# A change to a kernel

A Trainium2 kernel in raw Bass. Each change is traced through the code before it is run; then its result is given, and at the end why.

## The inputs

From the reference program:

~~~python
D_MODEL = 1024
BATCH = 1
SEQ = 512
DEPTH = 1
GRID_W = 64
Q_BLOCK = 128
ROPE_THETA = 10000.0
EPS = 1e-6
H_A = 8
QK_NOPE = 64
QK_ROPE = 32
V_DIM_A = 64
Q_LORA = 256
KV_LORA = 128
H_B = 8
KV_B = 2
HD_B = 64
D_FF = 4 * D_MODEL
PLE_DIM = 256
IN_SPLITS = [Q_LORA, KV_LORA + QK_ROPE, H_B * HD_B, KV_B * HD_B, KV_B * HD_B, D_MODEL, D_MODEL]
D_IN = sum(IN_SPLITS)
DEPTH_2 = 2
N_A_LAYERS = DEPTH_2 // 2
N_B_LAYERS = DEPTH_2 - N_A_LAYERS
GDN_HEADS = 8
GDN_DK = 128
GDN_DV = 128
GDN_QK_WIDTH = GDN_HEADS * GDN_DK
GDN_V_WIDTH = GDN_HEADS * GDN_DV
GDN_CONV = 4
GDN_CHUNK = 64
GDN_IN_WIDTH = 2 * GDN_QK_WIDTH + 2 * GDN_V_WIDTH + 2 * GDN_HEADS
FOX_HEADS = 16
FOX_HD = 64
FOX_WIDTH = FOX_HEADS * FOX_HD
FOX_QBLOCK = 128
KV_WIDTH = 2 * FOX_WIDTH + FOX_HEADS
D_FF_2 = int(math.ceil(8 * D_MODEL / 3 / 256) * 256)
RMS_EPS = 1e-6
_drawn_inputs = setup_inputs
def setup_inputs(seed=0):
    out = dict(first_inputs(seed))
    for name, value in second_inputs(seed + 1).items():
        if name != "x":
            out[name + "_2"] = value
    return out
def setup_inputs(seed=0):
    import zlib
    import numpy as np
    out = dict(_drawn_inputs(seed))
    spreads = {}
    factors = {'g_mix': 4.895, 'g_qa': 8.0, 'g_kva': 5.612, 'g_qn': 8.0, 'g_kn': 8.0, 'g_ple': 25.83}
    for name, (base, spread) in spreads.items():
        noise = np.random.default_rng([zlib.crc32(name.encode()), seed]).standard_normal(out[name].shape)
        drawn = base * np.exp(spread * noise) if base else spread * noise
        out[name] = __import__('jax').numpy.asarray(drawn.astype(out[name].dtype))
    for name, factor in factors.items():
        out[name] = (out[name] * factor).astype(out[name].dtype)
    return out
~~~

## The kernel

This version passes the check below. Parts that the changes do not touch are left out, as marked.

~~~python
import math
import numpy as np
P = 128
T = 512
TT = T // P
D = 1024
DT = D // P
EPS = 1e-6
GRID_W = 64
ROPE_THETA = 10000.0
HEADS = 8
NOPE, ROPE, DV_A = 64, 32, 64
# ... lines 13 to 27 left out
SOLVE = 32
# ... lines 29 to 88 left out
class Stage:
# ... lines 90 to 93 left out
    def sem(self, name):
        s = self.stack.enter_context(self.nc.semaphore(f"{self.label}_{name}"))
        self.sems.append(s)
        return s
# ... lines 98 to 129 left out
        self.products = enter(nc.semaphore("products_done"))
# ... lines 131 to 136 left out
        self.total = n
        self.width, self.tiles_before, tiles = [], [0], 0
        for _, segments in plan:
# ... lines 140 to 302 left out
def build_program(nc, w, plan, constants, tables, out):
# ... lines 304 to 320 left out
    with ctx:
        weights = Weights(nc, enter, plan, w["weights"])
# ... lines 323 to 327 left out
        psum = enter(nc.psum_tensor("psum", [P, 8, T], f32))
# ... lines 329 to 358 left out
        def front(gates, split, q_a, k_a, v_a, qk_b, v_b):
# ... lines 360 to 379 left out
            with stage("front", 152) as s:
# ... lines 381 to 391 left out
                swapped, scaled, turned_scaled, in_place = [s.sem(n) for n in ("swapped", "scaled", "turned_scaled", "in_place")]
# ... lines 393 to 399 left out
                with nc.Block() as block:
                    @block.sync
                    def _(sp):
                        weights.load(sp, 0)
                        sp.dma_start(gains[:], w["gains"]).then_inc(gains_in, 16)
                        for n in range(4):
                            sp.dma_start(x[:, 2 * n:2 * n + 2, :], w["x"][:, 2 * n:2 * n + 2, :]).then_inc(x_in[n], 16)
                        sp.dma_start(const[:], constants[:, 0:N_SMALL_CONST]).then_inc(const_in, 16)
                        weights.load(sp, 1)
                        sp.dma_start(table[:], tables.rearrange("n p t -> p n t")).then_inc(table_in, 16)
                        sp.dma_start(conv[:], w["conv"]).then_inc(conv_in, 16)
                        weights.load_for(sp, "mixer_in")
                        weights.load_for(sp, "latent_up")
                        weights.load_for(sp, "gates")
                    @block.tensor
                    def _(pe):
# ... lines 416 to 520 left out
                    def _(act):
# ... lines 522 to 574 left out
                    def _(pool):
                        pool.wait_ge(weights.products, weights.tiles_before[latent_chunk + 1])
                        pool.wait_ge(in_place, 1)
                        for h in range(HEADS):
                            nc.gpsimd.tensor_copy(k_a[NOPE:DQ_A, h, :], k_pe[NOPE:DQ_A, :])
                        for h in range(HEADS):
                            tile, buffer, _, _ = jobs[1 + h // 4]
                            rows = slice(h % 4 * ROPE, (h % 4 + 1) * ROPE)
                            if h % 4 == 0:
                                pool.wait_ge(scaled, 2 + h // 4)
                                pool.wait_ge(turned_scaled, 2 + h // 4)
                            nc.gpsimd.tensor_tensor(out=q_a[NOPE:DQ_A, h, :], in0=tile[rows], in1=buffer[rows], op=ALU.add)
                    @block.vector
                    def _(dve):
# ... lines 589 to 698 left out
        def attention(label, pairs, out_split, forget=False, prob=None, decayed=None, at=None):
# ... lines 700 to 702 left out
            with stage(label, at) as s:
# ... lines 704 to 722 left out
                with nc.Block() as block:
                    @block.tensor
                    def _(pe):
# ... lines 726 to 775 left out
                    def _(dve):
                        def maximum(step):
                            if step >= len(steps):
                                return
                            pair, qt = steps[step]
                            n = keys(qt)
                            for head in range(2):
                                u = 2 * step + head
                                dve.wait_ge(scored, u + 1)
                                if forget:
                                    if u == 0:
                                        pair.wait_decay(dve)
                                    if u >= 4:
                                        dve.wait_ge(exp_ready, u - 3)
                                    nc.vector.tensor_tensor_reduce(
                                        out=decayed[:, u % 4, 0:n], in0=psum[:, u % 4, 0:n], in1=pair.decay(head, n), scale=-1.0,
                                        scalar=3.0e38, op0=ALU.add, op1=ALU.min, accum_out=small[:, 0, u:u + 1]).then_inc(max_ready, 1)
                                else:
                                    nc.vector.tensor_reduce(small[:, 0, u:u + 1], psum[:, u % 4, 0:n], AX.X, ALU.max,
                                                            negate=True).then_inc(max_ready, 1)
                        def finish(step):
                            pair, qt = steps[step]
                            if qt == last_of_pair:
                                dve.wait_ge(high_ready, step // TT + 1)
                                nc.vector.tensor_tensor(out=out_split[:, 1, pair.out, :], in0=psum[:, result_bank(step), :],
                                                        in1=out_split[:, 0, pair.out, :].bitcast(f32),
                                                        op=ALU.subtract).then_inc(stored, 1)
                        maximum(0)
                        maximum(1)
                        for step in range(len(steps)):
                            dve.wait_ge(exp_ready, 2 * step + 2)
                            nc.vector.reciprocal(small[:, 2, 2 * step:2 * step + 2],
                                                 small[:, 1, 2 * step:2 * step + 2]).then_inc(inverted, 1)
                            n = keys(steps[step][1])
                            dve.wait_ge(inverted, step + 1)
                            for u in (2 * step, 2 * step + 1):
                                nc.vector.tensor_scalar(prob_tiles[:, u % 6, 0:n], prob_tiles[:, u % 6, 0:n], small[:, 2, u:u + 1], None,
                                                        ALU.mult).then_inc(normed, 1)
                            maximum(step + 2)
                            if step >= 2:
                                finish(step - 2)
                        finish(len(steps) - 1)
                    @block.scalar
                    def _(act):
                        if forget:
                            nc.scalar.copy(identity_16[:], identity).then_inc(bias_ready, 1)
                            nc.scalar.copy(bias_16[:], constant("causal_bias")).then_inc(bias_ready, 1)
                        def exponent(step):
                            if step >= len(steps):
                                return
                            pair, qt = steps[step]
                            n = keys(qt)
                            for head in range(2):
                                u = 2 * step + head
                                act.wait_ge(max_ready, u + 1)
                                if u >= 6:
                                    act.wait_ge(turned, u - 5)
                                source = decayed[:, u % 4, 0:n] if forget else psum[:, u % 4, 0:n]
                                nc.scalar.activation(prob_tiles[:, u % 6, 0:n], source, ACT.Exp, bias=small[:, 0, u:u + 1],
                                                     scale=-1.0 if forget else 1.0,
                                                     accum_out=small[:, 1, u:u + 1]).then_inc(exp_ready, 1)
                        def finish(step):
                            pair, qt = steps[step]
                            if qt == last_of_pair:
                                act.wait_ge(attended, step + 1)
                                nc.scalar.copy(out_split[:, 0, pair.out, :], psum[:, result_bank(step), :]).then_inc(high_ready, 1)
                        exponent(0)
                        for step in range(len(steps)):
                            exponent(step + 1)
                            if step >= 2:
                                finish(step - 2)
                            n = keys(steps[step][1])
                            for u in (2 * step, 2 * step + 1):
                                act.wait_ge(turned, u + 1)
                                if step >= 3:
                                    act.wait_ge(attended, step - 2)
                                nc.scalar.copy(prob_t[:, u % 6, 0:n], psum[:, 4 + u % 2, 0:n]).then_inc(turned_act, 1)
                        finish(len(steps) - 1)
# ... lines 854 to 1071 left out
        class Mlp:
# ... lines 1073 to 1091 left out
            def tensor(self, pe):
# ... lines 1093 to 1121 left out
                pe.wait_ge(self.before.added, 6)
# ... lines 1123 to 1134 left out
            def scalar(self, act):
                weights.split_high(act, Chunk(self.start + 2))
                for half in range(2):
                    for i in range(self.half_tiles):
# ... lines 1139 to 1142 left out
                        if n >= 2:
                            act.wait_ge(self.squared, n - 1)
                        nc.scalar.activation(self.relu[:, i % 2, :], psum[:, self.bank_of(half, i), :], ACT.Relu).then_inc(self.rectified, 1)
                        act.wait_ge(self.squared, n + 1)
# ... lines 1147 to 1154 left out
                for m in range(DT):
                    act.wait_ge(self.added, DT + m + 1)
# ... lines 1157 to 1162 left out
            def vector(self, dve):
                def scale(half, m):
                    n = DT * half + m
                    dve.wait_ge(weights.products, weights.tiles_before[self.down_chunk(half, self.half_chunks - 1)] + m + 1)
                    if n >= 2:
                        dve.wait_ge(self.added, n - 1)
                    nc.vector.tensor_tensor(out=self.scaled[:, m % 2, :], in0=psum[:, self.out_bank[m], :], in1=self.entry.factor[:],
                                            op=ALU.mult).then_inc(self.read, 1)
                def add(half, m):
                    dve.wait_ge(self.read, DT * half + m + 1)
                    nc.vector.tensor_tensor(out=x[:, m, :], in0=self.scaled[:, m % 2, :], in1=x[:, m, :],
                                            op=ALU.add).then_inc(self.added, 1)
# ... lines 1175 to 1177 left out
                for half in range(2):
                    for i in range(self.half_tiles):
# ... lines 1180 to 1183 left out
                        nc.vector.tensor_tensor(out=self.square[:, i % 2, :], in0=self.relu[:, i % 2, :], in1=self.relu[:, i % 2, :],
                                                op=ALU.mult).then_inc(self.squared, 1)
# ... lines 1186 to 1211 left out
        class Embedding:
            def __init__(self, s, p_tiles, p_split, kept):
                self.p_tiles, self.p_split, self.kept, self.start = p_tiles, p_split, kept, weights.start["ple"]
                self.p_in, self.high_ready, self.low_ready, self.read = [s.sem(f"p_{n}") for n in ("in", "high_ready", "low_ready", "read")]
# ... lines 1216 to 1239 left out
        class PleGate:
            def __init__(self, s, entry, embedding, following, rings):
# ... lines 1242 to 1245 left out
                self.read, self.tanh_ready, self.gated_ready, self.added = [
                    s.sem(f"ple_{n}") for n in ("read", "tanh_ready", "gated_ready", "added")]
# ... lines 1248 to 1267 left out
            def scalar(self, act):
# ... lines 1269 to 1274 left out
                for t in range(DT + 1):
# ... lines 1276 to 1280 left out
                    if 1 <= t < DT:
                        act.wait_ge(self.added, t)
# ... lines 1283 to 1286 left out
                act.wait_ge(self.added, DT)
                self.following.square(act, DT - 1)
                self.following.first_high(act, DT - 1)
            def vector(self, dve):
# ... lines 1291 to 1294 left out
                for t in range(DT + 2):
# ... lines 1296 to 1303 left out
                    if 1 <= t <= DT:
                        dve.wait_ge(self.tanh_ready, t)
                        if t >= 3:
                            dve.wait_ge(self.added, t - 2)
# ... lines 1308 to 1311 left out
                        nc.vector.tensor_tensor(out=x[:, t - 1, :], in0=x[:, t - 1, :], in1=self.gated[:, (t - 1) % 2, :],
                                                op=ALU.add).then_inc(self.added, 1)
# ... lines 1314 to 1318 left out
        class FinalEntry:
            sum_bank, factor_bank, residual_bank = 6, 7, 6
            def __init__(self, s, first_split, split, scratch, residual_factor):
# ... lines 1322 to 1326 left out
                (self.gains_ready, self.first_high_done, self.first_low_done, self.squared, self.gain_squared, self.accumulated,
                 self.gain_accumulated, self.summed, self.steps, self.rooted, self.inverted, self.spread, self.factor_ready,
                 self.residual_spread, self.residual_ready, self.scaled, self.high_done, self.low_done) = [s.sem(f"final_{n}") for n in (
# ... lines 1330 to 1348 left out
            def square(self, act, t):
# ... lines 1350 to 1352 left out
                nc.scalar.activation(square_sum[:] if t == 0 else self.squares[:, t % 2, :], x[:, t, :], ACT.Square).then_inc(self.squared, 1)
                nc.scalar.activation(self.gain_sum if t == 0 else self.gain_squares[:, t % 2, :], x[:, t, :], ACT.Square,
                                     scale=gain("g_final", t)).then_inc(self.gain_squared, 1)
            def accumulate(self, dve, t):
                if t == 0:
                    return
                dve.wait_ge(self.squared, t + 1)
# ... lines 1360 to 1377 left out
            def factors(self, dve):
                mean, inverse, ratio, under_root, inverted = (self.stat[:, 0, :], self.stat[:, 2, :], self.stat[:, 3, :],
                                                              self.stat[:, 0:2, :], self.stat[:, 6:8, :])
                dve.wait_ge(self.summed, 1)
                nc.vector.tensor_scalar(mean, psum[:, self.sum_bank, 0:TT], 1.0 / D, EPS, ALU.mult, ALU.add).then_inc(self.steps, 1)
                dve.wait_ge(self.steps, 1)
                nc.vector.reciprocal(inverse, mean).then_inc(self.steps, 1)
# ... lines 1385 to 1390 left out
                dve.wait_ge(self.rooted, 1)
                nc.vector.reciprocal(inverted, self.stat[:, 4:6, :]).then_inc(self.inverted, 1)
            def roots(self, act):
                act.wait_ge(self.steps, 4)
                nc.scalar.activation(self.stat[:, 4:6, :], self.stat[:, 0:2, :], ACT.Sqrt).then_inc(self.rooted, 1)
            def spread_factors(self, pe):
                pe.wait_ge(self.inverted, 1)
# ... lines 1398 to 1412 left out
            def high(self, act, t):
                act.wait_ge(self.scaled, t + 1)
                nc.scalar.copy(self.split[:, 0, t, :], self.ring[:, t % 4, :]).then_inc(self.high_done, 1)
            def operand(self, dve):
                dve.wait_ge(self.factor_ready, 1)
                for t in range(DT + 1):
                    if t < DT:
                        nc.vector.scalar_tensor_tensor(out=self.ring[:, t % 4, :], in0=x[:, t, :], scalar=self.gains[:, t:t + 1],
                                                       in1=self.factor, op0=ALU.mult, op1=ALU.mult).then_inc(self.scaled, 1)
# ... lines 1422 to 1430 left out
        class Closing:
            def __init__(self, s, prefix, gain_after, out_bank, last_tiles, ring, factor, following,
                         next_chunk, next_squares, floor=None):
# ... lines 1434 to 1438 left out
                (self.squared, self.accumulated, self.saved, self.summed, self.mean, self.root, self.inverted) = [
                    s.sem(f"{prefix}_{n}") for n in (
                        "squared", "accumulated", "saved", "result_summed", "result_mean", "result_root", "result_inverted")]
                (self.spread, self.factor_copied, self.scaled_ready) = [
                    s.sem(f"{prefix}_{n}") for n in ("result_spread", "factor_copied", "scaled_ready")]
                self.added, self.next_squared, self.next_summed, self.part_summed, self.part_mean = [
                    s.sem(f"{prefix}_{n}") for n in ("added", "next_squared", "next_summed", "part_summed", "part_mean")]
            def tensor(self, pe):
# ... lines 1447 to 1452 left out
                pe.wait_ge(self.squared, DT)
# ... lines 1454 to 1457 left out
                pe.wait_ge(self.inverted, 1)
# ... lines 1459 to 1463 left out
            def load_roots(self, act):
                nc.scalar.activation(self.stat[:, 3, 0:1], ones, ACT.Sqrt)
            def square(self, act, m):
                act.wait_ge(weights.products, self.last_tiles + m + 1)
# ... lines 1468 to 1470 left out
                nc.scalar.activation(target, psum[:, self.out_bank[m], :], ACT.Square).then_inc(self.squared, 1)
# ... lines 1472 to 1474 left out
            def scalar(self, act):
                act.wait_ge(self.mean, 1)
                nc.scalar.activation(self.stat[:, 1, :], self.stat[:, 0, :], ACT.Sqrt).then_inc(self.root, 1)
                act.wait_ge(self.scaled_ready, 1)
                nc.scalar.copy(self.factor[:], psum[:, self.out_bank[1], :]).then_inc(self.factor_copied, 1)
                for m in range(DT):
                    act.wait_ge(self.added, m + 1)
# ... lines 1482 to 1484 left out
            def accumulate(self, dve, m):
                dve.wait_ge(self.squared, m + 1)
# ... lines 1487 to 1490 left out
            def factors(self, dve):
# ... lines 1492 to 1494 left out
                if self.floor is None:
                    nc.vector.tensor_scalar(stat[:, 0, :], part, 1.0 / D, EPS, ALU.mult, ALU.add).then_inc(self.part_mean, 1)
                else:
                    nc.vector.scalar_tensor_tensor(out=stat[:, 0, :], in0=part, scalar=1.0 / D, in1=self.floor,
# ... lines 1499 to 1501 left out
                nc.vector.scalar_tensor_tensor(out=stat[:, 0, :], in0=psum[:, self.out_bank[1], 0:TT], scalar=1.0 / D, in1=stat[:, 0, :],
                                               op0=ALU.mult, op1=ALU.add).then_inc(self.mean, 1)
                dve.wait_ge(self.root, 1)
                nc.vector.reciprocal(stat[:, 2, :], stat[:, 1, :]).then_inc(self.inverted, 1)
            def scale(self, dve, m):
                target = self.scaled[:, m % 4, :]
# ... lines 1508 to 1519 left out
            def add(self, dve, m, added):
                dve.wait_ge(self.scaled_ready, m + 1)
                nc.vector.tensor_tensor(out=x[:, m, :], in0=x[:, m, :], in1=self.scaled[:, m % 4, :], op=ALU.add).then_inc(added, 1)
            def vector(self, dve):
                self.factors(dve)
                for m in range(DT):
                    self.scale(dve, m)
                    if m >= 2:
                        self.entry.low(dve, m - 2)
                    self.add(dve, m, self.added)
                for m in (DT - 2, DT - 1):
                    self.entry.low(dve, m)
                for m in range(1, DT):
                    dve.wait_ge(self.next_squared, m + 1)
                    if m >= 2:
                        dve.wait_ge(self.next_summed, m - 1)
                    nc.vector.tensor_tensor(out=square_sum[:], in0=square_sum[:], in1=self.next_squares[:, m, :],
                                            op=ALU.add).then_inc(self.next_summed, 1)
        class TokenClosing:
            def __init__(self, s, banks, last_tiles, floor, turned_x, end_gain, results, junk):
# ... lines 1540 to 1549 stand in the diff
                for m in range(DT):
                    last = nc.tensor.transpose(psum[:, 6 + m // 4, m % 4 * P:(m % 4 + 1) * P], x[:, m, j * P:(j + 1) * P], identity)
                last.then_inc(self.x_turned, 1)
            def keep_x(self, act, j):
                act.wait_ge(self.x_turned, j + 1)
                nc.scalar.copy(self.turned_x[:, j, :].rearrange("p (b c) -> p b c", b=2), psum[:, 6:8, :]).then_inc(self.x_kept, 1)
            def load_gain(self, sp, tiles):
                sp.wait_ge(weights.products, tiles)
                sp.dma_start(self.end_gain[:], w["end_gain"]).then_inc(self.gain_in, 16)
# ... lines 1559 to 1565 stand in the diff
                nc.scalar.activation(self.stat[:, 4, 0:1], ones, ACT.Sqrt)
# ... lines 1567 to 1573 stand in the diff
                        act.wait_ge(weights.products, self.last_tiles + n + 1)
                        if n >= 2:
                            act.wait_ge(self.squared, n - 1)
                        nc.scalar.activation(self.junk[:, half, :], psum[:, self.banks[n], :], ACT.Square,
                                             accum_out=self.stat[:, 0, n:n + 1]).then_inc(self.squared, 1)
# ... lines 1579 to 1615 stand in the diff
                self.split, self.closing, self.before, self.chunks = split, closing, before, DT // 2
            def sync(self, sp):
                weights.load_for(sp, self.label)
            def tensor(self, pe):
                start, split, before, out_bank = self.start, self.split, self.before, self.closing.out_bank
                def free(bank):
                    if before is not None:
                        before.wait_bank(pe, bank)
                    return bank
                pe.wait_ge(weights.low_ready, start + 1)
                high, low = weights.parts(Chunk(start), DT)
                for k in range(DT):
                    if before is not None:
                        before.wait_tile(pe, k)
                    for m in range(2):
                        sl = slice(m * P, (m + 1) * P)
                        last = product(psum[:, free(out_bank[m]) if k == 0 else out_bank[m], :], (high[:, k, sl], low[:, k, sl]),
                                       (split[:, 0, k, :], split[:, 1, k, :]), k == 0, k == DT - 1)
# ... lines 1634 to 1639 left out
                self.closing.tensor(pe)
            def scalar(self, act):
                weights.split_high(act, Chunk(self.start + 1))
                self.closing.load_roots(act)
                for c in range(self.chunks):
                    self.closing.square(act, 2 * c)
                    self.closing.square(act, 2 * c + 1)
                    if c + 2 <= self.chunks:
                        weights.split_high(act, Chunk(self.start + c + 2))
                    if c + 2 == self.chunks:
                        weights.split_high(act, Chunk(self.closing.next_chunk))
                self.closing.scalar(act)
            def vector(self, dve):
                weights.split_low_vector(dve, self.start + 1)
                for c in range(self.chunks):
                    for m in (2 * c, 2 * c + 1):
                        if 1 <= m < DT - 1:
                            self.closing.accumulate(dve, m)
                    if c + 2 <= self.chunks:
                        weights.split_low_vector(dve, self.start + c + 2)
                    if c + 2 == self.chunks:
                        weights.split_low_vector(dve, self.closing.next_chunk)
                self.closing.vector(dve)
        class GatedFeedForward:
            def __init__(self, s, label, entry, before, closing, hidden, ring):
                self.label, self.start, self.entry, self.before, self.closing = label, weights.start[label], entry, before, closing
                self.f_tiles, self.down_chunks = D_FF2 // P, D_FF2 // 256
                self.hidden, self.by_tokens = hidden, isinstance(closing, TokenClosing)
                self.gate, self.tanh, self.gated, self.inner = [ring[:, at:at + 2, :] for at in (0, 2, 4, 6)]
                (self.gate_ready, self.tanh_ready, self.gated_ready, self.inner_ready, self.high_ready, self.hidden_ready) = [
                    s.sem(f"{label}_{n}") for n in (
# ... lines 1671 to 1677 left out
            def tensor(self, pe):
                start, f_tiles, split, bank_of, hidden = self.start, self.f_tiles, self.entry.split, self.bank_of, self.hidden
                self.entry.first_chunks(pe, start, (0, 1, 2, 3))
                self.entry.sum_squares(pe, self.before.next_summed)
# ... lines 1682 to 1685 left out
                for f in range(3, f_tiles):
# ... lines 1687 to 1691 left out
                    if self.by_tokens and f in self.turns:
                        if f == 4:
                            pe.wait_ge(self.before.added, DT)
                            pe.wait_ge(self.entry.factor_ready, 1)
                        self.closing.turn_x(pe, self.turns.index(f))
                for c in range(self.down_chunks):
# ... lines 1698 to 1700 left out
                    for m in range(DT):
                        if c == 0:
                            if m < 2:
                                pe.wait_ge(self.entry.factor_ready, 1)
                                if self.by_tokens:
                                    pe.wait_ge(self.closing.x_kept, TT)
                            else:
                                pe.wait_ge((self.gate_ready, self.inner_ready)[m % 2], f_tiles - 3 + m // 2)
                        for k in range(2):
                            first, end = c == k == 0, c == self.down_chunks - 1 and k == 1
                            if self.by_tokens:
                                j, half = m // 2, m % 2
                                token, sl = slice(j * P, (j + 1) * P), slice(half * T, (half + 1) * T)
                                last = product(psum[:, self.closing.banks[m], :], [hidden[:, n, 2 * c + k, token] for n in range(2)],
# ... lines 1715 to 1747 left out
            def vector(self, dve):
# ... lines 1749 to 1751 left out
                dve.wait_ge(entry.mean, 1)
# ... lines 1753 to 1792 left out
        def gdn_project(ahead_of, split, qkv, z2, lower, columns, scratch, kept, spare, inverses):
# ... lines 1794 to 1812 left out
            with stage("gdn_in", 133) as s:
# ... lines 1814 to 1828 left out
                (bank_free, tap_done, convolved, tanh_ready, activated, z_read, squared, rows_summed, rows_logged, logs_turned, selector_ready, consts_in, col_dve, col_act, col_pe,
                 rows_written, diff_ready, diff_exp, kk_done, lower_ready, solver_in, made, taken, eye_in, rows_at) = [s.sem(n) for n in (
# ... lines 1831 to 1833 left out
                grown_in = [s.sem(f"grown_in_{n}") for n in range(2)]
                blocks_out, written, zeroed = s.sem("blocks_out"), s.sem("written"), s.sem("zeroed")
                ba_ready, ba_turned, first_scaled = s.sem("ba_ready"), s.sem("ba_turned"), s.sem("first_scaled")
# ... lines 1837 to 1848 left out
                with nc.Block() as block:
                    @block.sync
                    def _(sp_):
# ... lines 1852 to 1904 left out
                    def _(pe):
                        def row_sums(side):
                            pe.wait_ge(squared, GH * (side + 1))
# ... lines 1908 to 2006 left out
                    def _(act):
# ... lines 2008 to 2020 left out
                        for o in range(n_tiles):
# ... lines 2022 to 2033 left out
                            if 1 <= o <= GH or GH + 5 <= o < 2 * GH + 5:
                                i = o - 1 if o <= GH else o - 5
                                act.wait_ge(activated, i + 1)
                                nc.scalar.activation(squares_of(i), qkv[:, order[i], :], ACT.Square).then_inc(squared, 1)
# ... lines 2038 to 2065 left out
                    def _(pool):
                        nc.gpsimd.memset(selector[:], 0.0).then_inc(selector_ready, 1)
                        nc.gpsimd.memset(log_floor[:, 0:1], 4.0 * EPS)
                        nc.gpsimd.memset(log_floor[:, 1:2], 4.0 * EPS * P)
                        pool.wait_ge(selector_ready, 1)
                        nc.gpsimd.memset(selector[:, 31:32], 1.0).then_inc(selector_ready, 1)
                        pool.wait_ge(lower_ready, 2 * TT)
                        pool.wait_ge(logs_turned, 2)
                        pool.wait_ge(col_act, 7)
                        pool.wait_ge(rows_out, 16)
                        nc.gpsimd.memset(inverse[:], 0.0).then_inc(zeroed, 1)
                        nc.gpsimd.memset(inverse_t[:, 1:TT, :, :], 0.0).then_inc(zeroed, 1)
                        pool.wait_ge(taken, SOLVE - 1)
                        nc.gpsimd.memset(inverse_t[:, 0, :, :], 0.0).then_inc(zeroed, 1)
                    @block.vector
                    def _(dve):
# ... lines 2082 to 2110 left out
                        def solve(j):
# ... lines 2112 to 2118 left out
                            rest, done = SOLVE - 1 - j, j + 1
# ... lines 2120 to 2225 left out
        class GdnChain:
            def __init__(self, s, qkv, z2, lower, columns, kept, spare, inverses, split):
                NH = TT * GH
                to_rows, _, _, _, inverse_in, rows_out = kept
# ... lines 2230 to 2423 left out
                def gpsimd(pool):
                    for n in range(1, TT):
                        pool.wait_ge(growth_ready, n)
                        wait_job(pool, ("qk", n, 1))
                        nc.gpsimd.tensor_tensor(out=qkv[:, 0:GH, n * P:(n + 1) * P], in0=qkv[:, 0:GH, n * P:(n + 1) * P], in1=growth[:],
                                                op=ALU.mult).then_inc(qg_ready, 1)
# ... lines 2430 to 2507 left out
                def vector(dve):
# ... lines 2509 to 2580 left out
                    def sums(n):
                        at = slice(n * GH, (n + 1) * GH)
                        for half in range(2):
                            heads = slice(4 * half, 4 * half + 4)
                            dve.wait_ge(squared, 2 * n + half + 1)
# ... lines 2586 to 2588 left out
                        nc.vector.tensor_scalar(stat[:, 1, at], stat[:, 0, at], 1.0 / P, EPS, ALU.mult, ALU.add).then_inc(mean, 1)
                    def gate(n):
                        dve.wait_ge(root, n + 1)
                        at = slice(n * GH, (n + 1) * GH)
                        nc.vector.reciprocal(stat[:, 3, at], stat[:, 2, at]).then_inc(inverted, 1)
                        dve.wait_ge(inverted, n + 1)
# ... lines 2595 to 2600 left out
                    def last_sum(half):
# ... lines 2602 to 2604 left out
                        dve.wait_ge(squared, 2 * n + half + 1)
                        nc.vector.tensor_reduce(stat[:, 0, at], squares[:, heads, :], AX.X, ALU.add).then_inc(summed, 1)
                        dve.wait_ge(summed, 2 * n + half + 1)
                        nc.vector.tensor_scalar(stat[:, 1, at], stat[:, 0, at], 1.0 / P, EPS, ALU.mult, ALU.add).then_inc(mean, 1)
                    def last_gate(half):
# ... lines 2610 to 2612 left out
                        nc.vector.reciprocal(stat[:, 3, at], stat[:, 2, at]).then_inc(inverted, 1)
                        dve.wait_ge(inverted, n + half + 1)
# ... lines 2615 to 2668 left out
        class ForgetIn:
            def __init__(self, s, entry, before, query_gain, query_split, keys, queries, values, minus_c, minus_c_in, rows):
# ... lines 2671 to 2675 left out
                self.kept = nc.dram_tensor("minus_c_rows", (FOX_HEADS, T), f32, kind="Internal").ap()
                (self.query_high, self.query_low, self.evicted, self.values_read, self.bias_in, self.gated, self.step,
                 self.exp_ready, self.ln_ready, self.written) = [s.sem(n) for n in (
# ... lines 2679 to 2830 left out
        turned_x, end_gain = place("turned_x", 0, [P, TT, D]), place("end_gain", 32, [P, D])
# ... lines 2832 to 2869 left out
        kept = [nc.dram_tensor(name, shape, f32, kind="Internal").ap() for name, shape in (
            ("gdn_rows", (2, TT * GH, P)), ("gdn_blocks", (4, TT, GH, SOLVE, SOLVE)),
            ("gdn_inverse", (4, TT, GH, SOLVE, SOLVE)), ("gdn_inverse_t", (4, TT, GH, SOLVE, SOLVE)))]
        kept.append(enter(nc.semaphore("gdn_inverse_in")))
        kept.append(enter(nc.semaphore("gdn_rows_out")))
        minus_c_in = enter(nc.semaphore("minus_c_loaded"))
        gdn_project(ahead_of, split, qkv, z2, lower, columns, scratch, kept, spare, (inverse, inverse_t))
        def feed_forward_entry(s, layer):
            return NextEntry(s, f"ffn{layer}", lambda t: gain("pre_ffn_norm_2", layer * DT + t), split, factor, 6, 7)
        def projection(s, label, layer, entry, operand, before=None):
            closing = Closing(s, label, lambda t: gain("post_mix_norm_2", layer * DT + t), tuple(range(DT)),
                              weights.tiles_before[weights.start[label]], ring, factor, following=entry,
                              next_chunk=weights.start[f"ffn{layer}"] + 1, next_squares=late)
            return Projection(s, label, operand, closing, before)
        def feed_forward(s, layer, entry, before, following=None, next_chunk=None, next_squares=None):
            label = f"ffn{layer}"
            banks, last_tiles = (6, 7, 2, 3, 4, 5, 0, 1), weights.tiles_before[weights.end(label) - 1]
            if following is None:
                closing = TokenClosing(s, banks, last_tiles, entry.stat[:, 3, :], turned_x, end_gain, end_results, end_junk)
            else:
                closing = Closing(s, label, lambda t: gain("post_ffn_norm_2", layer * DT + t), banks, last_tiles, ring, factor,
                                  following, next_chunk, next_squares, entry.stat[:, 3, :])
            return GatedFeedForward(s, label, entry, before, closing, hidden, ring)
# ... lines 2893 to 2896 left out
        with stage("mixed", 154) as s:
# ... lines 2898 to 2901 left out
            ffn = feed_forward(s, 0, ffn_entry, mix_out.closing, fox_entry, weights.start["fox_in"] + 1, keys)
            fox_in = ForgetIn(s, fox_entry, ffn.closing, lambda t: gain("pre_mix_norm_2", DT + t), query_split, keys,
                              queries, values, minus_c, minus_c_in, ring)
            with nc.Block() as block:
                @block.tensor
                def _(pe):
                    chain.tensor(pe)
                    mix_out.tensor(pe)
                    ffn.tensor(pe)
                    fox_in.tensor(pe)
                @block.sync
                def _(sp):
                    chain.sync(sp)
                    mix_out.sync(sp)
                    ffn.sync(sp)
                    fox_in.sync(sp)
                @block.gpsimd
                def _(pool):
                    chain.gpsimd(pool)
                @block.scalar
                def _(act):
                    chain.scalar(act)
                    mix_out.scalar(act)
                    ffn.scalar(act)
                    fox_in.scalar(act)
                @block.vector
                def _(dve):
                    chain.vector(dve)
                    mix_out.vector(dve)
                    ffn.vector(dve)
                    fox_in.vector(dve)
        attention("fox", [ForgetPair(n, queries, keys, values, minus_c, minus_c_in) for n in range(FOX_HEADS // 2)],
                  split, forget=True, prob=ring[:, 0:6, :], decayed=decayed, at=0)
        with stage("last", 154) as s:
            ffn_entry = feed_forward_entry(s, 1)
            fox_out = projection(s, "fox_out", 1, ffn_entry, split)
            ffn = feed_forward(s, 1, ffn_entry, fox_out.closing)
            with nc.Block() as block:
                @block.sync
                def _(sp):
                    fox_out.sync(sp)
                    ffn.sync(sp)
                    ffn.closing.load_gain(sp, weights.tiles_before[ffn.start + ffn.f_tiles])
                    ffn.closing.store(sp)
                @block.tensor
                def _(pe):
                    fox_out.tensor(pe)
                    ffn.tensor(pe)
                @block.scalar
# ... lines 2951 to 2959 stand in the diff
                    ffn.vector(dve)
def kernel(**inputs):
    import concourse.bacc as bacc
    from concourse import mybir
    from concourse.bass_utils import run_bass_kernel_spmd
    nc = bacc.Bacc("TRN2", target_bir_lowering=False, num_devices=1, dynamic_dma_scratch_size=1024)
    inputs = {name: np.asarray(value) for name, value in inputs.items()}
    packed, plan = pack_weights(weight_plan(inputs))
    laid_out = {
        "x": feature_tiles(inputs["x"][0]),
        "p": feature_tiles(inputs["p"][0, 0]),
        "gains": gain_columns(inputs),
        "conv": np.ascontiguousarray(inputs["gdn_conv_2"][0].reshape(N_CONV, P).T),
        "weights": packed,
        "head_rows": np.tile(np.stack([inputs["gdn_a_log_2"][0], inputs["gdn_dt_bias_2"][0]])[None], (P, 1, 1)),
        "gate_gain": np.tile(inputs["gdn_out_norm_2"].reshape(1, P), (P, 1)),
        "end_gain": np.tile(inputs["post_ffn_norm_2"].reshape(2, 1, D)[1], (P, 1)),
# ... lines 2977 to 2987 left out
    out = nc.dram_tensor("out", (TT, P, D), mybir.dt.float32, kind="ExternalOutput").ap()
    build_program(nc, handles, plan, constants, tables, out)
    result = run_bass_kernel_spmd(nc, [arrays], core_ids=[0])
    return np.asarray(result.results[0]["out"]).reshape(1, T, D)
~~~

## The check

Each version is built for the chip and then run in the instruction-level simulator with its race detector on. The run must end, and the outputs must be finite and agree with the reference within bounds. A version can fail by a data race, a semaphore race, a deadlock, NaN or inf, wrong values, a read of memory that it has not written, or a refusal by the build. The simulator fills memory that was never written with NaN and refuses most reads of bytes that still belong to an earlier tile. The race detector takes semaphore waits and drains, with what follows from them, as order. Queue order serves between TensorE's matmuls and transposes, except in the row-tile case below; on another engine it does not order a compute instruction's write after an earlier compute instruction's read, whatever the distance. It also counts as data races, when nothing orders them, two engines on one PSUM bank and 32-partition quadrant, reads included; two matmuls from different row tiles of one tiling mode into one bank and quadrant; and two Pool instructions in which different Q7 cores both read or both write the same 16 partitions, the cores being counted from each operand's start partition. A wait on an engine's compute instruction covers its earlier compute instructions. Most reads of SBUF or PSUM bytes last written under another tensor's name are refused, padding included.

## Change 1, to the kernel above

~~~diff
--- before.py
+++ after.py
@@ -1540,10 +1540,9 @@
                 self.banks, self.last_tiles, self.floor = banks, last_tiles, floor
                 self.turned_x, self.end_gain, self.results, self.junk = turned_x, end_gain, results, junk
                 self.stat = s.sbuf("end_stat", [P, 5, 2 * TT], f32)
-                (self.gain_in, self.x_turned, self.x_kept, self.squared, self.total, self.mean, self.rooted, self.inverted, self.scaled,
-                 self.first_added, self.second_added, self.stored) = [s.sem("end_" + n) for n in (
-                    "gain_in", "x_turned", "x_kept", "squared", "total", "mean", "rooted", "inverted", "scaled", "first_added",
-                    "second_added", "stored")]
+                (self.gain_in, self.x_turned, self.x_kept, self.squared, self.half_mean, self.mean, self.rooted, self.inverted,
+                 self.scaled, self.added, self.stored) = [s.sem("end_" + n) for n in (
+                    "gain_in", "x_turned", "x_kept", "squared", "half_mean", "mean", "rooted", "inverted", "scaled", "added", "stored")]
             def turn_x(self, pe, j):
                 if j >= 1:
                     pe.wait_ge(self.x_kept, j)
@@ -1559,7 +1558,7 @@
             def store(self, sp):
                 for j in range(TT):
                     for half in range(2):
-                        sp.wait_ge((self.first_added, self.second_added)[half], j + 1)
+                        sp.wait_ge(self.added, 2 * j + half + 1)
                         sp.dma_start(out[j, :, half * T:(half + 1) * T], self.results[:, 2 * j + half, :]).then_inc(self.stored, 16)
                 sp.wait_ge(self.stored, 16 * 2 * TT)
             def load_roots(self, act):
@@ -1567,7 +1566,7 @@
             def scalar(self, act):
                 def root(j):
                     act.wait_ge(self.mean, j + 1)
-                    nc.scalar.activation(self.stat[:, 2, j:j + 1], self.stat[:, 1, j:j + 1], ACT.Sqrt).then_inc(self.rooted, 1)
+                    nc.scalar.activation(self.stat[:, 2, j:j + 1], self.stat[:, 1, 2 * j + 1:2 * j + 2], ACT.Sqrt).then_inc(self.rooted, 1)
                 for j in range(TT):
                     for half in range(2):
                         n = 2 * j + half
@@ -1579,37 +1578,40 @@
                         if half == 0 and j >= 1:
                             root(j - 1)
                 root(TT - 1)
-            def gpsimd(self, pool):
-                for j in range(TT):
-                    pool.wait_ge(self.scaled, 2 * j + 1)
-                    nc.gpsimd.tensor_tensor(out=self.results[:, 2 * j, :], in0=self.results[:, 2 * j, :], in1=self.turned_x[:, j, 0:T],
-                                            op=ALU.add).then_inc(self.first_added, 1)
             def vector(self, dve):
                 stat = self.stat
-                def add(j):
-                    dve.wait_ge(self.scaled, 2 * j + 2)
-                    nc.vector.tensor_tensor(out=self.results[:, 2 * j + 1, :], in0=self.results[:, 2 * j + 1, :],
-                                            in1=self.turned_x[:, j, T:2 * T], op=ALU.add).then_inc(self.second_added, 1)
-                dve.wait_ge(self.gain_in, 16)
-                dve.wait_ge(self.x_kept, TT)
-                for j in range(TT):
-                    dve.wait_ge(self.squared, 2 * j + 2)
-                    nc.vector.tensor_tensor(out=stat[:, 0, 2 * j:2 * j + 1], in0=stat[:, 0, 2 * j:2 * j + 1],
-                                            in1=stat[:, 0, 2 * j + 1:2 * j + 2], op=ALU.add).then_inc(self.total, 1)
-                    dve.wait_ge(self.total, j + 1)
-                    nc.vector.scalar_tensor_tensor(out=stat[:, 1, j:j + 1], in0=stat[:, 0, 2 * j:2 * j + 1], scalar=1.0 / D,
-                                                   in1=self.floor[:, j:j + 1], op0=ALU.mult, op1=ALU.add).then_inc(self.mean, 1)
-                    if j >= 1:
-                        add(j - 1)
+                def gained(n):
+                    dve.wait_ge(weights.products, self.last_tiles + n + 1)
+                    nc.vector.tensor_tensor(out=self.results[:, n, :], in0=psum[:, self.banks[n], :],
+                                            in1=self.end_gain[:, n % 2 * T:(n % 2 + 1) * T], op=ALU.mult).then_inc(self.scaled, 1)
+                def part_of_mean(n, before, done):
+                    dve.wait_ge(self.squared, n + 1)
+                    nc.vector.scalar_tensor_tensor(out=stat[:, 1, n:n + 1], in0=stat[:, 0, n:n + 1], scalar=1.0 / D, in1=before,
+                                                   op0=ALU.mult, op1=ALU.add).then_inc(done, 1)
+                def close(j):
                     dve.wait_ge(self.rooted, j + 1)
                     nc.vector.reciprocal(stat[:, 3, j:j + 1], stat[:, 2, j:j + 1]).then_inc(self.inverted, 1)
                     dve.wait_ge(self.inverted, j + 1)
                     for half in range(2):
                         n = 2 * j + half
-                        nc.vector.scalar_tensor_tensor(out=self.results[:, n, :], in0=psum[:, self.banks[n], :], scalar=stat[:, 3, j:j + 1],
-                                                       in1=self.end_gain[:, half * T:(half + 1) * T], op0=ALU.mult,
-                                                       op1=ALU.mult).then_inc(self.scaled, 1)
-                add(TT - 1)
+                        dve.wait_ge(self.scaled, n + 1)
+                        nc.vector.scalar_tensor_tensor(out=self.results[:, n, :], in0=self.results[:, n, :], scalar=stat[:, 3, j:j + 1],
+                                                       in1=self.turned_x[:, j, half * T:(half + 1) * T], op0=ALU.mult,
+                                                       op1=ALU.add).then_inc(self.added, 1)
+                dve.wait_ge(self.gain_in, 16)
+                dve.wait_ge(self.x_kept, TT)
+                for j in range(TT):
+                    gained(2 * j)
+                    part_of_mean(2 * j, self.floor[:, j:j + 1], self.half_mean)
+                    if j >= 1:
+                        close(j - 1)
+                    dve.wait_ge(self.half_mean, j + 1)
+                    if j < TT - 1:
+                        gained(2 * j + 1)
+                    part_of_mean(2 * j + 1, stat[:, 1, 2 * j:2 * j + 1], self.mean)
+                    if j == TT - 1:
+                        gained(2 * j + 1)
+                close(TT - 1)
         class Projection:
             def __init__(self, s, label, split, closing, before=None):
                 self.start, self.label = weights.start[label], label
@@ -2951,9 +2953,6 @@
                 def _(act):
                     fox_out.scalar(act)
                     ffn.scalar(act)
-                @block.gpsimd
-                def _(pool):
-                    ffn.closing.gpsimd(pool)
                 @block.vector
                 def _(dve):
                     fox_out.vector(dve)
~~~

### Trace

1. The diff, hunk by hunk.
- Hunk 1: semaphores `total`, `first_added`, `second_added` go; `half_mean` and `added` come.
- Hunk 2: `store` waits `added >= 2*j + half + 1` before the DMA of `results[:, 2*j + half, :]`.
- Hunk 3: `root(j)` reads `stat[:, 1, 2*j+1:2*j+2]` instead of `stat[:, 1, j:j+1]`.
- Hunk 4: `gpsimd` goes. `vector` is rewritten into `gained(n)` (reads `psum[:, banks[n], :]` and `end_gain`, writes `results[:, n, :]`, increments `scaled`), `part_of_mean` (reads `stat[:, 0, n]`, writes `stat[:, 1, n]`, increments `half_mean` or `mean`) and `close(j)` (reciprocal into `stat[:, 3, j]`, in-place update of `results`, increments `added`).
- Hunk 5: the Pool block of stage "last" goes.

2. Constants. TT = 4, so n runs 0 to 7. `banks = (6, 7, 2, 3, 4, 5, 0, 1)`. `stat` is [128, 5, 8]; the largest new column is 2*3+1 = 7, inside the bound. `end_gain[:, n % 2 * T:(n % 2 + 1) * T]` spans 0:512 or 512:1024 of a [128, 1024] tensor.

3. Operand legality. `gained` has one PSUM input and one SBUF input, output in SBUF. The Trainium skill, "PSUM — Partial Sum Buffer", allows VectorE at most one tensor input from PSUM; that holds. In `close`, `results`, `turned_x` and the pointer scalar `stat[:, 3, j:j+1]` all start at partition 0. In `part_of_mean`, both inputs are [128, 1] from partition 0. The build has nothing to refuse in these lines.

4. The ScalarE stream, L = `last_tiles`.
- For each n: `act.wait_ge(weights.products, self.last_tiles + n + 1)`, for n >= 2 `act.wait_ge(self.squared, n - 1)`, then `ACT.Square` reading `psum[:, self.banks[n], :]`, incrementing `squared`.
- Order: sq0, sq1, sq2, root0, sq3, sq4, root1, sq5, sq6, root2, sq7, root3.
- `root(j)` waits `mean >= j + 1`. These are the only waits of ScalarE on VectorE in this function.

5. The VectorE stream.
- j = 0: g0, pm0, wait `half_mean >= 1`, g1, pm1.
- j = 1: g2, pm2, close0, wait `half_mean >= 2`, g3, pm3.
- j = 2: g4, pm4, close1, wait 3, g5, pm5.
- j = 3: g6, pm6, close2, wait 4, pm7, g7. Then close3.

6. Are the VectorE read and the ScalarE read of one bank ordered? In the old code the PSUM read of bank n came after `dve.wait_ge(self.squared, 2 * j + 2)`, which put both Squares of tile j ahead of it. The new `gained(n)` waits only `dve.wait_ge(weights.products, self.last_tiles + n + 1)`, the same count that releases sq n.
- n = 0, bank 6: before g0 VectorE has waited on `gain_in >= 16`, `x_kept >= 4` and `products >= L + 1`. `x_kept` is raised by the copies in `keep_x`; a wait on them covers earlier ScalarE instructions only. TensorE waits `x_kept >= TT` before its first product into bank 6, so those copies precede sq0. `squared >= 1` is first waited on in pm0, after g0. So sq0 is not ordered before g0.
- The other direction: sq0 waits only on `products`. No instruction of ScalarE or TensorE waits on `scaled`; only `close` does. g0 is not ordered before sq0.
- n = 1, bank 7: before g1 VectorE has seen `squared >= 1` only, which covers sq0. sq1 waits `products >= L + 2` alone. Unordered too.
- n = 3, bank 3: close0 waited `rooted >= 1`; root0 follows sq2 and precedes sq3, so it covers sq2 only. sq3 comes after `mean >= 1` (pm1), which covers g1 and not g3. Unordered.
- n = 4, bank 4: seen `squared >= 4`, needed 5. n = 6, bank 0: seen `squared >= 6` and `rooted >= 2`, needed 7.
- n = 7, bank 1: pm7 runs first and waits `squared >= 8`, so g7 follows sq7. This one bank is ordered.
Both reads cover all 128 partitions and the whole bank. The check counts two engines on one bank and quadrant as a data race, reads included, and the same skill page warns that a ScalarE read with a VectorE read raises the collision error. Seven unordered pairs stand, n = 0 to 6.

7. Can the streams deadlock? g0 needs products; pm0 needs sq0; pm1 needs sq1 and raises `mean` to 1; root0 needs that after sq2; pm2 needs sq2; close0 needs root0. Middle: pm3 needs sq3, which follows root0; root1 needs `mean >= 2` from pm3; close1 comes after pm3 and pm4 (sq4 precedes root1). Last: pm7 needs sq7, after root2, which needs pm5; root3 needs pm7; close3 needs root3. Every wait points to an earlier instruction, so no cycle forms.

8. Semaphore counts. `scaled` rises in the order g0 to g7, all on VectorE; close(j) waits 2j+1 and 2j+2. For close0 both g0 and g1 are issued; for close3 g7 is issued just ahead and `scaled >= 8` guards the read of `results[:, 7, :]`. `half_mean` and `mean` each reach 4, `added` reaches 8, matching the last store wait 2*3+1+1 = 8. Each has one incrementing engine, hence no ambiguous wait.

9. `stat` accesses. pm(2j+1) reads `stat[:, 1, 2j]` after `dve.wait_ge(self.half_mean, j + 1)`. root(j) reads `stat[:, 1, 2j+1]` after `mean >= j + 1`. The reciprocal follows `rooted >= j + 1`, and its use follows `inverted >= j + 1`. Each column is written once before its read.

10. The first write of `results[:, n, :]` now comes earlier, after `products >= L + n + 1` rather than after the norm. Does an earlier user of those bytes remain live? The placement of `end_results` is left out, so this is not decided from the printed lines.

11. Removed Pool block. Its waits were `scaled >= 2j + 1`; its increment `first_added` fed only `store`. The add now sits in `close`, with `turned_x` covered by `dve.wait_ge(self.x_kept, TT)` and `end_gain` by `gain_in >= 16`.

12. Values. Mean: s0/D + floor, then s1/D plus that, equal to (s0 + s1)/D + floor. Result: (psum × gain) × inverse + x, the old product in another order, a rounding difference only.

13. Weighing. Shapes, operands, counts, liveness and arithmetic close. The fault of step 6 rests on missing order, so it holds on every schedule for a detector that goes by waits. It is met first at bank 6, where `gained(0)` and the first `ACT.Square` are both released by `products >= last_tiles + 1`. The open question of step 10 would be of the same or a later kind. The forecast is a data race, a PSUM bank conflict between ScalarE and VectorE.

Verdict before the run: it fails with a data race (chance of passing: 3 in 100).

### Result

The version failed with a data race.

~~~text
PsumBankConflict: PSUM bank conflict (core 0): Activation READ(psum) and the earlier DVE READ(psum) both use PSUM bank 6, partitions 0-31, and nothing orders them: the earlier instruction is DVE instruction #1674 and engine Activation is only synchronized with DVE instructions through #1673.
Prior Instruction I-17580 : DVE TensorTensor wait:S[products_done]>=587 out=[dt.float32@end_results_set:[[4096, 128], [1, 512]]] in=[dt.float32@psum_set+3072:[[4096, 128], [1, 512]], dt.float32@end_gain_set:[[1024, 128], [1, 512]]] op=AluOpType.mult  update:S[last_end_scaled]++1
Current Instruction I-17123 : ACT Activation wait:S[products_done]>=587 out=[dt.float32@end_junk_set:[[1024, 128], [1, 512]], dt.float32@last_end_stat_set:[[40, 128], [1, 1]]] in=[dt.float32@psum_set+3072:[[4096, 128], [1, 512]], 0, 1, 0] func=ActivationFunctionType.Square  update:S[last_end_squared]++1
~~~

## Trying a fix

Step 6 found it: DVE `gained(0)` (I-17580) and Activation `Square` (I-17123) read bank 6, both released at `products_done` 587; Activation is synchronized only through DVE #1673, not #1674. Waiting for `squared` inside `gained` orders banks n = 0 to 6 and keeps the early gain multiply.

~~~diff
--- before.py
+++ after.py
@@ -1582,5 +1582,5 @@
                 stat = self.stat
                 def gained(n):
-                    dve.wait_ge(weights.products, self.last_tiles + n + 1)
+                    dve.wait_ge(self.squared, n + 1)
                     nc.vector.tensor_tensor(out=self.results[:, n, :], in0=psum[:, self.banks[n], :],
                                             in1=self.end_gain[:, n % 2 * T:(n % 2 + 1) * T], op=ALU.mult).then_inc(self.scaled, 1)
~~~

Each `gained(n)` now follows the `Square` of its bank, and through it the `products` count. No wait circle forms: `root(0)`, ahead of the fourth `Square`, needs `mean >= 1`, raised before `gained(3)`; later tiles repeat this. No count changes. What remains is an earlier user of the `end_results` bytes, whose placement is left out; the first write still follows the first `Square` and its products, so that risk looks small. Chance of passing: 93 in 100.

The patched version passed the check.

The run confirms the one-line patch, which was not run on a chip; the check reported no bank conflict on any of the seven banks. It cures the fault: each VectorE read now follows the Square of its bank. Given up is only the chance that `gained(n)` starts before that Square ends; the gain multiply still precedes the norm. The placement of `end_results`, named in the forecast as left out, raised no error.

## Why change 1 failed

The deciding rule comes from the check and from the Trainium skill, "PSUM — Partial Sum Buffer": two engines may not touch one bank and 32-partition quadrant at once, reads included. Before the change, the VectorE reads were protected by `dve.wait_ge(self.squared, 2 * j + 2)`.

A chip would be harmed too (not run): by that page, a ScalarE read overlapping a VectorE read raises the collision error with status 1004 and mostly returns wrong data.

The trace in hindsight. Step 6 decided it. The other six unordered pairs (n = 1 to 6, banks 7, 2, 3, 4, 5, 0) were not reached by the first run; the patched version orders them by the same wait. Step 10 rested on the left-out placement of `end_results` and stayed open. The patched version first writes `results[:, n, :]` after `squared >= n + 1`, still before the norm, and the check raised nothing there.

To carry over. When a VectorE read of a PSUM bank is moved earlier so that it waits only on the matmul's semaphore, list every ScalarE access of that bank and find the wait that orders the two. Two engines' reads of one bank and 32-partition quadrant that are released by the same producer count can still collide.
